# A change to a kernel

A Trainium2 kernel in Tile. Each change is traced through the code before it is run; then its result is given, and at the end why.

## The inputs

From the reference program:

~~~python
D_MODEL = 1024
BATCH = 1
SEQ = 512
DEPTH = 2
DEC_BATCH = 8
DEC_SEQ = 8
PAST_LEN = 2048
PAGE_SIZE = 128
N_A_LAYERS = DEPTH // 2
N_B_LAYERS = DEPTH - N_A_LAYERS
EXPAND = 2
D_INNER = EXPAND * D_MODEL
A_HEAD_K = 128
A_HEADS = D_INNER // A_HEAD_K
A_HEAD_V = D_INNER // A_HEADS
A_CHUNK = 32
B_HEAD_DIM = 64
B_HEADS = D_INNER // B_HEAD_DIM
B_KV_HEADS = B_HEADS // 8
B_GROUP = B_HEADS // B_KV_HEADS
WINDOW = 128
KV_WIDTH = 2 * B_KV_HEADS * B_HEAD_DIM
EPS = 1e-6
F32 = jnp.float32
kernel_name = 'yoco_hgrn2_swa_sink_step'
_drawn_inputs = setup_inputs
def setup_inputs(seed: int = 0) -> dict:
    key = jax.random.key(seed)
    ks = jax.random.split(key, 17)
    nrm = lambda k, shape, s=1.0: s * jax.random.normal(k, shape, F32)
    wb = min(WINDOW, PAST_LEN)
    return {
        'x_prompt': nrm(ks[0], (BATCH, SEQ, D_MODEL)),
        'x_sample': nrm(ks[1], (DEC_BATCH, DEC_SEQ, D_MODEL)),
        'state_hgrn': nrm(ks[2], (N_A_LAYERS, DEC_BATCH, A_HEADS, A_HEAD_K, A_HEAD_V), 0.3),
        'cache_kv_window': nrm(ks[3], (DEC_BATCH, wb, 2, B_KV_HEADS, B_HEAD_DIM)),
        'w_in_a': nrm(ks[4], (N_A_LAYERS, D_MODEL, 4 * D_INNER), D_MODEL ** -0.5),
        'w_out_a': nrm(ks[5], (N_A_LAYERS, D_INNER, D_MODEL), D_INNER ** -0.5),
        'norm_a': 1.0 + nrm(ks[6], (N_A_LAYERS, D_MODEL), 0.02),
        'onorm_a': 1.0 + nrm(ks[7], (N_A_LAYERS, A_HEAD_V), 0.02),
        'lower_bounds_a': 1.0 + nrm(ks[8], (N_A_LAYERS, D_INNER), 0.5),
        'norm_kv': 1.0 + nrm(ks[9], (D_MODEL,), 0.02),
        'w_kv': nrm(ks[10], (D_MODEL, KV_WIDTH), D_MODEL ** -0.5),
        'w_in_b': nrm(ks[11], (N_B_LAYERS, D_MODEL, 2 * D_INNER), D_MODEL ** -0.5),
        'w_out_b': nrm(ks[12], (N_B_LAYERS, D_INNER, D_MODEL), D_INNER ** -0.5),
        'norm_b': 1.0 + nrm(ks[13], (N_B_LAYERS, D_MODEL), 0.02),
        'sinks_b': nrm(ks[14], (N_B_LAYERS, B_HEADS)),
        'norm_f': 1.0 + nrm(ks[15], (D_MODEL,), 0.02),
    }
def setup_inputs(seed=0):
    import zlib
    import numpy as np
    out = dict(_drawn_inputs(seed))
    spreads = {}
    factors = {'state_hgrn': 2.936,
     'onorm_a': 5.14,
     'norm_kv': 2.845,
     'norm_b': 8.0,
     'sinks_b': 7.788,
     'norm_f': 2.846}
    for name, (base, spread) in spreads.items():
        noise = np.random.default_rng([zlib.crc32(name.encode()), seed]).standard_normal(out[name].shape)
        drawn = base * np.exp(spread * noise) if base else spread * noise
        out[name] = jnp.asarray(drawn.astype(out[name].dtype))
    for name, factor in factors.items():
        out[name] = (out[name] * factor).astype(out[name].dtype)
    return out
~~~

## The kernel

This version passes the check below. Parts that the changes do not touch are left out, as marked.

~~~python
import math
from contextlib import ExitStack
import concourse.bass as bass
import concourse.tile as tile
from concourse import mybir
from concourse._compat import with_exitstack
from concourse.masks import make_identity
F32 = mybir.dt.float32
F32R = mybir.dt.float32r
I32 = mybir.dt.int32
U8 = mybir.dt.uint8
AF = mybir.ActivationFunctionType
ALU = mybir.AluOpType
PSUM = bass.MemoryType.PSUM
P = 128
D = 1024
KT = D // P
LP = 512
DB = 8
DL = 8
LS = DB * DL
T = LP + LS
HN = T // 2
DI = 2048
NH = 16
NC = LP // P
NHB = 32
HD = 64
NG = 4
EPS = 1e-6
# ... lines 31 to 36 stand in the diff
    return bass.AP(
        tensor=a.tensor,
        offset=a.offset + p0 * pd[0] + off,
        ap=[[pd[0], pd[1] if np_ is None else np_]] + [list(d) for d in dims],
    )
@with_exitstack
def yoco_kernel(
    ctx: ExitStack,
# ... lines 45 to 66 left out
    kvw_sample,
):
    nc = tc.nc
    act, dve, pool, pe, sp = nc.scalar, nc.vector, nc.gpsimd, nc.tensor, nc.sync
    act.preload_act_table_set("natural_log_exp_and_others")
# ... lines 72 to 83 stand in the diff
    dve.memset(ones, 1.0)
    eps_c = cst.tile([P, 1], F32, name="eps_c")
    dve.memset(eps_c, EPS)
    vecs = cst.tile([64, P], F32, name="vecs")
    dve.memset(vecs, 0.0)
    row = 0
    vcol = {}
    for name, ap, n in (
        ("norm_a", norm_a.rearrange("o (k p) -> (o k) p", p=P), KT),
        ("norm_kv", norm_kv.rearrange("(k p) -> k p", p=P), KT),
        ("norm_b", norm_b.rearrange("o (k p) -> (o k) p", p=P), KT),
        ("norm_f", norm_f.rearrange("(k p) -> k p", p=P), KT),
# ... lines 96 to 105 left out
    def vec(name, i):
        r, _ = vcol[name]
# ... lines 108 to 119 left out
    lndf = cst.tile([P, NH], F32, name="lndf")
# ... lines 121 to 138 left out
    with tc.tile_pool(name="mtp", bufs=1) as mtp:
# ... lines 140 to 155 left out
    bmask = cst.tile([P, DB], F32, name="bmask")
    bi = cst.tile([P, DB], I32, name="bi")
    pool.iota(bi, [[0, DB]], base=0, channel_multiplier=1)
    dve.tensor_scalar(bi, bi, 63, None, ALU.bitwise_and)
    dve.tensor_scalar(bi, bi, 3, None, ALU.logical_shift_right)
    dve.tensor_tensor(bmask, bi, ti[:, :DB], ALU.is_equal)
# ... lines 162 to 176 stand in the diff
        for n, (k, w, x) in enumerate(terms):
            for j in js:
                pe.matmul(
                    pm[:, j, :HN],
                    w[:, k * width + c0 : k * width + c0 + P],
                    x(k, j),
                    start=n == 0,
                    stop=n == len(terms) - 1,
                )
    def xview(t):
        return lambda k, j: t[:, k, j * HN : (j + 1) * HN]
    def ps2(pm):
        return pm[:, :, :HN]
    def s2(t):
        return t.rearrange("p (j n) -> p j n", j=2)
    with tc.tile_pool(name="start", bufs=1) as stp:
# ... lines 193 to 198 left out
        for i in range(5):
            n = P if i < 4 else LS
            xt = stp.tile([P, D], F32, name=f"xt{i}")
            src = x_prompt[0, i * P : (i + 1) * P, :] if i < 4 else x_sample.rearrange("b t d -> (b t) d")
# ... lines 203 to 208 left out
        act.activation(rst, ssq, AF.Ln, bias=eps_c, scale=1.0 / D)
        act.activation(rst, rst, AF.Exp, scale=-0.5)
        for k in range(KT):
            pt = misc(f"pt0_{k}")
# ... lines 213 to 215 left out
        pt = misc("pt0_s")
# ... lines 217 to 219 left out
        pb = main("pb0")
        diag = stp.tile([P, 5, P], F32, name="diag")
        for i in range(5):
            n = P if i < 4 else LS
            dve.tensor_scalar(diag[:n, i, :n], ident[:n, :n], rst[:n, i : i + 1], None, ALU.mult)
            pe.matmul(
                pb[:, i // 4, (i % 4) * P : (i % 4) * P + n], ones[:n, :], diag[:n, i, :n], start=True, stop=True
            )
        dve.tensor_copy(rbc[:, :LP], pb[:, 0, :])
        dve.tensor_copy(rbc[:, LP:], pb[:, 1, :LS])
        for k in range(KT):
            u = tmp0[k % 2]
# ... lines 232 to 282 stand in the diff
        r = slice(j * HN, (j + 1) * HN)
        for k in range(0, KT, 2):
            sq = pool_.tile([P, 2, HN], F32, tag="nsq", name=f"nsq_{name}{j}_{k}", bufs=2)
            act.activation(sq, hT[:, k : k + 2, r], AF.Square)
            for c in range(2):
                pe.matmul(pss[:, :HN], ones, sq[:, c, :], start=k + c == 0, stop=k + c == KT - 1)
        rt = pool_.tile([P, HN], F32, tag="nr", name=f"nr_{name}{j}", bufs=2)
        act.activation(rt, pss[:, :HN], AF.Ln, bias=eps_c, scale=1.0 / D)
        act.activation(rt, rt, AF.Exp, scale=-0.5)
        return rt
    def scaled(rt, gname, hi, lo, pool_, j):
        r = slice(j * HN, (j + 1) * HN)
# ... lines 295 to 299 left out
    with ExitStack() as actx:
        wk = actx.enter_context(tc.tile_pool(name="wk", bufs=1))
        ogp = actx.enter_context(tc.tile_pool(name="ogp", bufs=5))
        per = actx.enter_context(tc.tile_pool(name="per", bufs=1))
# ... lines 304 to 311 left out
        for i in range(2):
# ... lines 313 to 324 left out
            OFF.append(per.tile([P, 2, NC, 4], F32, name=f"OFF{i}"))
        def tt(name, tag="t", bufs=5):
            return wk.tile([P, T], F32, tag=tag, name=name, bufs=bufs)
        def log1pexp(ps, name):
            l = tt(f"l{name}")
            act.activation(s2(l), ps2(ps), AF.Abs)
            act.activation(l, l, AF.Exp, scale=-1.0)
            act.activation(l, l, AF.Ln, bias=1.0)
            return l
        def silu_arg(ps, name):
            l = log1pexp(ps, name)
            dve.scalar_tensor_tensor(s2(l), ps2(ps), 0.0, s2(l), ALU.min, ALU.subtract)
            act.activation(l, l, AF.Exp)
            return l
        def weights_in(h, part):
            c = part * DI + h * P
            return split_weights(w_in_a[0, :, c : c + P].rearrange("(k p) c -> p k c", p=P), f"a{h}_{part}")
        def head_main(h):
            st = {}
            KQ = wk.tile([P, 2, T], F32, tag="KQ", name=f"KQ{h}", bufs=2)
            NB = wk.tile([P, 2, T], F32, tag="NB", name=f"NB{h}", bufs=2)
            st["KQ"], st["NB"] = KQ, NB
# ... lines 347 to 358 stand in the diff
            lf = tt(f"lf{h}", tag="lf", bufs=1)
            dve.tensor_add(lf, l, ka)
            X = Xs[h % 2]
            X4 = X.rearrange("p (n j) -> p n j", j=4)
            L4 = lf.rearrange("p (n j) -> p n j", j=4)
            dve.tensor_scalar(X4[:, :, 2:4], L4[:, :, 2:4], -CLAMP, None, ALU.max)
            dve.tensor_add(X4[:, :, 3:4], X4[:, :, 3:4], X4[:, :, 2:3])
            dve.tensor_scalar(X4[:, :, 0:1], L4[:, :, 1:2], -1.0, CLAMP, ALU.mult, ALU.min)
            dve.tensor_tensor_scan(NB[:, 1, :], rmask, lf, 0.0, ALU.mult, ALU.add)
# ... lines 368 to 381 stand in the diff
            vt = wk.tile([P, NC, P], F32, tag="vt", name=f"vt{h}", bufs=2)
            act.copy(vt.rearrange("p c e -> p (c e)"), pvt)
            pvs = misc(f"pvs{h}")
            pe.transpose(pvs[:, 0:P], iT[:, LP:], ident)
            vsh = wk.tile([P, P], F32R, tag="vsh", name=f"vsh{h}", bufs=1)
            vsl = wk.tile([P, P], F32R, tag="vsl", name=f"vsl{h}", bufs=1)
            vs = wk.tile([LS, P], F32, tag="vs", name=f"vs{h}", bufs=2)
            act.copy(vsh, pvs[:, 0:P])
            act.copy(vs, pvs[:LS, 0:P])
            dve.tensor_tensor(vsl, pvs[:, 0:P], vsh.bitcast(F32), ALU.subtract)
            vbs = []
            for half in range(2):
                vb = []
                for nm, vv in (("h", vsh), ("l", vsl)):
                    t = wk.tile([P, 4, P], F32R, tag=f"vb{nm}{half}", name=f"vb{nm}{half}_{h}", bufs=1)
                    pool.tensor_tensor(
                        t,
                        view(vv.bitcast(F32), [[0, 4], [1, P]]),
                        view(bmask, [[1, 4], [0, P]], off=4 * half),
                        ALU.mult,
                    )
                    vb.append(t)
                vbs.append(vb)
            st["v"] = vt, vs, vbs
            w = weights_in(h, 3)
# ... lines 407 to 414 stand in the diff
            return view(t.rearrange("p a n -> p (a n)"), [[2 * h, nblk], [T + h, 2], [1, h]])
        def lref(t, h, nblk):
            return view(t.rearrange("p a n -> p (a n)"), [[2 * h, nblk], [T, 2], [0, h]], off=h - 1)
        def flat(t, h, nblk):
            return t[:, : 2 * h * nblk].rearrange("p (n s j) -> p n s j", s=2, j=h)
        def head_rec(h, st):
            KQ, NB, sg = st["KQ"], st["NB"], st["sg"]
            vt, vs, vbs = st["v"]
# ... lines 423 to 484 left out
            KL = wk.tile([P, 2, T], F32, tag="KL", name=f"KL{h}", bufs=1)
# ... lines 486 to 491 left out
            for c in range(NC):
                c0 = c * P
# ... lines 494 to 512 left out
            for hh, mu in ((8, m8u), (4, m4u), (0, mlu)):
                pl = misc(f"pl{hh}_{h}")
                for c in range(NC):
                    c0 = c * P
                    if hh:
                        lt, rt = Gs[hh][:, c0 : c0 + P], Gs[hh][:, c0 : c0 + P]
                    else:
                        lt, rt = KL[:, 0, c0 : c0 + P], KL[:, 1, c0 : c0 + P]
# ... lines 521 to 546 left out
            ks = wk.tile([P, P], F32R, tag="ks", name=f"ks{h}", bufs=1)
# ... lines 548 to 568 left out
            po = misc(f"poT{h}")
# ... lines 570 to 624 left out
            act.activation(sq, sq, AF.Exp, scale=-0.5)
            dve.scalar_tensor_tensor(osb, osb, vec("onorm", 0), sq, ALU.mult, ALU.mult)
            dve.tensor_mul(osb, osb, sg)
            oh = ogp.tile([P, T], F32R, tag="oh", name=f"oh{h}")
            ol = ogp.tile([P, T], F32R, tag="ol", name=f"ol{h}")
            act.copy(oh, osb)
            dve.tensor_tensor(ol, osb, oh.bitcast(F32), ALU.subtract)
            return oh, ol
        outs = []
        st = head_main(0)
        for h in range(NH):
            outs.append(head_rec(h, st))
# ... lines 637 to 646 stand in the diff
        dve.tensor_tensor(amask[:, 0, :], ti, si, ALU.is_lt)
        dve.tensor_tensor(amask[:, 1, :], ti, si, ALU.is_gt)
        dve.tensor_scalar(amask, amask, NEG, None, ALU.mult)
        smask = per.tile([P, 4, 192], F32, name="smask")
        tmpb = tc.tile_pool(name="tmpb", bufs=1)
# ... lines 652 to 655 left out
        for bp in range(1, 4):
            dve.tensor_copy(smask[:, bp, :P], smask[:, 0, :P])
# ... lines 658 to 665 left out
        for bp in range(4):
# ... lines 667 to 673 left out
        snk = per.tile([P, NHB], F32, name="snk")
        sp.dma_start(snk, bass.AP(tensor=sinks_b.tensor, offset=sinks_b.offset, ap=[[0, P], [1, NHB]]))
        nsnk = per.tile([P, NHB], F32, name="nsnk")
        dve.tensor_scalar(nsnk, snk, -1.0, None, ALU.mult)
        snr = per.tile([P, NG], F32, name="snr")
        nsnr = per.tile([P, NG], F32, name="nsnr")
# ... lines 680 to 683 left out
        dve.tensor_tensor(smk8, ph8, ti[:, :8], ALU.is_equal)
        s8 = per.tile([P, NG, 8], F32, name="s8")
        dve.tensor_tensor(s8, snk.rearrange("p (g h) -> p g h", h=8), view(smk8, [[0, NG], [1, 8]]), ALU.mult)
        dve.tensor_reduce(snr, s8, mybir.AxisListType.X, ALU.add)
# ... lines 688 to 694 stand in the diff
            kcT = per.tile([P, DB, P], F32, tag="kcT", name=f"kcT{c}", bufs=1)
            for b2 in range(2):
                pt = misc(f"pkc{c}_{b2}")
                for q in range(4):
                    pe.transpose(pt[:, q * P : (q + 1) * P], ck[:, b2 * 4 + q, :], ident)
                act.copy(kcT[:, 4 * b2 : 4 * b2 + 4, :], pt.rearrange("p (b s) -> p b s", b=4))
            return kcT, cv
        cache = load_cache(0)
# ... lines 703 to 705 left out
        KDh = per.tile([P, NG, LP], F32R, name="KDh")
        KDl = per.tile([P, NG, LP], F32R, name="KDl")
        Vh = per.tile([P, NC, 576], F32R, name="Vh")
        Vl = per.tile([P, NC, 576], F32R, name="Vl")
        for t in (Vh, Vl):
# ... lines 711 to 713 left out
        with tc.tile_pool(name="kvx", bufs=1) as kvx:
            kvo = kvx.tile([P, 512], F32, name="kvo")
            kvs = kvx.tile([LS, 512], F32, name="kvs")
            khi = kvx.tile([P, KT, T], F32R, name="khi")
            klo = kvx.tile([P, KT, T], F32R, name="klo")
            rts = []
            for j in range(2):
# ... lines 721 to 740 stand in the diff
                        r0 = slice(64 * gi, 64 * gi + 64)
                        for s in range(2):
                            o0 = slice(64 * s, 64 * s + 64)
                            act.copy(KDh[o0, g, :], kf[r0, :LP])
                        same, other = r0, slice(64 - 64 * gi, 128 - 64 * gi)
                        for o0 in (same, other):
                            dve.tensor_tensor(KDl[o0, g, :], kf[r0, :LP], KDh[r0, g, :].bitcast(F32), ALU.subtract)
                    act.copy(kS[:, c, :], kf[:, LP:])
                    pt = misc(f"pkw{c}")
                    pe.transpose(pt[:, :P], kf[:, LP - P : LP], ident)
                    pe.transpose(pt[:LS, P : 2 * P], kf[:, LP:], ident)
                    dve.tensor_copy(kvo[:, c * P : (c + 1) * P], pt[:, :P])
                    dve.tensor_copy(kvs[:, c * P : (c + 1) * P], pt[:LS, P : 2 * P])
                else:
                    g0 = 2 * (c - 2)
                    pt = misc(f"pvw{c}")
# ... lines 757 to 759 left out
                    for gi in range(2):
                        act.copy(Vh[:, :, (g0 + gi) * P + 64 : (g0 + gi + 1) * P], pt4[:, :, gi, :])
                        dve.tensor_tensor(
                            Vl[:, :, (g0 + gi) * P + 64 : (g0 + gi + 1) * P], pt4[:, :, gi, :], Vh[:, :, (g0 + gi) * P + 64 : (g0 + gi + 1) * P].bitcast(F32), ALU.subtract
                        )
                    dve.tensor_copy(kvo[:, c * P : (c + 1) * P], pt[:, 3 * P :])
                    pt2 = misc(f"pvs{c}")
                    pe.transpose(pt2[:LS, :P], kf[:, LP:], ident)
# ... lines 768 to 770 left out
            for bb in range(DB):
                sp.dma_start(co[bb, P - DL :, :], kvs[bb * DL : (bb + 1) * DL, :])
            for j in range(2):
                scaled(rts[j], "norm_b", xhi, xlo, kvx, j)
# ... lines 775 to 852 stand in the diff
                    bb = 2 * bp + e
                    rows = slice(64 * e, 64 * e + 64)
                    q = Qs[gr, bb, :, :].rearrange("p h i -> p (h i)")
                    pe.matmul(ps[rows, :P], q, kcT[gr, bb, :], start=True, stop=True)
                    pe.matmul(ps[rows, P:192], q, kS[gr, g // 2, :], start=True, stop=True)
                Pt = ab.tile([P, 192], F32, tag="Ps", name=f"P{nm}", bufs=2)
                st = ab.tile([P, 4], F32, tag="sts", name=f"st{nm}", bufs=2)
                dve.tensor_tensor_reduce(
                    Pt, ps[:, :192], smask[:, bp, :], 0.125, NEG, ALU.add, ALU.max, accum_out=st[:, 0:1]
                )
                dve.scalar_tensor_tensor(st[:, 0:1], st[:, 0:1], -1.0, nsnr[:, g : g + 1], ALU.mult, ALU.min)
                act.activation(st[:, 1:2], snr[:, g : g + 1], AF.Exp, bias=st[:, 0:1])
                act.activation(Pt, Pt, AF.Exp, bias=st[:, 0:1], accum_out=st[:, 2:3])
# ... lines 866 to 871 stand in the diff
                pT = ab.tile([P, 2, P], F32, tag="pT", name=f"pT{nm}", bufs=2)
                act.copy(pT[:, 0, :], pt[:, :P])
                act.copy(pT[:LS, 1, :], pt[:LS, P : 2 * P])
                for e in range(2):
                    bb = 2 * bp + e
                    o = po[:64, bb * 64 : bb * 64 + 64]
                    cs = slice(64 * (g % 2), 64 * (g % 2) + 64)
                    pe.matmul(o, cv[:, bb, cs], pT[:, 0, 64 * e : 64 * e + 64], start=True, stop=False)
# ... lines 880 to 885 stand in the diff
                    oS[64 * par : 64 * par + 64, :, :].rearrange("p m (b i) -> p m b i", i=8),
# ... lines 887 to 892 stand in the diff
            sgt = ab.tile([P, 2, LP], F32, tag="sgt", name=f"sgt{g}_{pp}", bufs=2)
# ... lines 894 to 964 stand in the diff
            r = slice(j * HN, (j + 1) * HN)
            rt = feature_norm("f", fp, j)
            for k in range(KT):
                dve.scalar_tensor_tensor(hT[:, k, r], hT[:, k, r], vec("norm_f", k), rt, ALU.mult, ALU.mult)
        for i in range(5):
            n = P if i < 4 else LS
            yt = fp.tile([P, D], F32, tag="yt", name=f"yt{i}", bufs=2)
            for half in range(2):
                pt = misc(f"py{i}_{half}")
                for q in range(4):
                    k = half * 4 + q
# ... lines 976 to 1005 left out
def kernel(**inputs):
# ... lines 1007 to 1013 left out
    for name in _INS:
        a = _np.ascontiguousarray(inputs[name])
        arrays[f"in_{name}_dram"] = a
        args.append(nc.dram_tensor(f"in_{name}_dram", a.shape, _mybir.dt.from_np(a.dtype), kind="ExternalInput").ap())
    for i, (shape, dtype) in enumerate(_OUTS):
        dt = _mybir.dt.from_np(_np.dtype(dtype))
        args.append(nc.dram_tensor(f"out_{i}_dram", shape, dt, kind="ExternalOutput").ap())
# ... lines 1021 to 1024 left out
~~~

## The check

Each version is built for the chip and then run in the instruction-level simulator with its race detector on. The run must end, and the outputs must be finite and agree with the reference within bounds. A version can fail by a data race, a semaphore race, a deadlock, NaN or inf, wrong values, a read of memory that it has not written, or a refusal by the build. The simulator fills memory that was never written with NaN and refuses most reads of bytes that still belong to an earlier tile. Tile gives a tile its slot at its first write; tiles of one tag take their slots in the order in which the code first writes them, while other ready work may be reordered; a deadlock over slots is found when the kernel is built.

## Change 1, to the kernel above

~~~diff
--- before.py
+++ after.py
@@ -31,6 +31,8 @@
 NEG = -1e30
 CLAMP = 28.0
 TINY = 2.0 ** -62
+LO_DVE = 3
+EARLY = 600
 def view(t, dims, off=0, p0=0, np_=None):
     a = t if isinstance(t, bass.AP) else t[:, :]
     pd = a.ap[0]
@@ -72,12 +74,17 @@
     cst = ctx.enter_context(tc.tile_pool(name="cst", bufs=1))
     wts = ctx.enter_context(tc.tile_pool(name="wts", bufs=2))
     res = ctx.enter_context(tc.tile_pool(name="res", bufs=1))
-    psm = ctx.enter_context(tc.tile_pool(name="psm", bufs=2, space=PSUM))
-    psx = ctx.enter_context(tc.tile_pool(name="psx", bufs=4, space=PSUM))
+    pactx = ctx.enter_context(ExitStack())
+    ps = {
+        "m": pactx.enter_context(tc.tile_pool(name="psm", bufs=2, space=PSUM)),
+        "x": pactx.enter_context(tc.tile_pool(name="psx", bufs=4, space=PSUM)),
+    }
     def misc(name):
-        return psx.tile([P, 512], F32, tag="x", name=name)
+        return ps["x"].tile([P, 512], F32, tag="x", name=name)
     def main(name):
-        return psm.tile([P, 2, 512], F32, tag="m", name=name)
+        return ps["m"].tile([P, 2, 512], F32, tag="m", name=name)
+    def half(name):
+        return ps["m"].tile([P, 512], F32, tag="m", name=name)
     ident = cst.tile([P, P], F32, name="ident")
     make_identity(nc, ident)
     ones = cst.tile([P, P], F32, name="ones")
@@ -162,15 +169,30 @@
     hT = res.tile([P, KT, T], F32, name="hT")
     xhi = res.tile([P, KT, T], F32R, name="xhi")
     xlo = res.tile([P, KT, T], F32R, name="xlo")
+    def early():
+        return tc.high_priority(offset=EARLY)
     def split_weights(src, name):
         n = src.shape[1] * src.shape[2]
-        raw = wts.tile([P, 1024], F32, tag="raw", name=f"raw_{name}")
+        raw = wts.tile([P, 1024], F32, tag="raw", name=f"raw_{name}", bufs=3)
         sp.dma_start(raw[:, :n].rearrange("p (a c) -> p a c", a=src.shape[1]), src)
         hi = wts.tile([P, 1024], F32R, tag="whi", name=f"whi_{name}")
         lo = wts.tile([P, 1024], F32R, tag="wlo", name=f"wlo_{name}")
         act.copy(hi[:, :n], raw[:, :n])
-        pool.tensor_tensor(lo[:, :n], raw[:, :n], hi[:, :n].bitcast(F32), ALU.subtract)
+        c = n * LO_DVE // 8
+        for eng, r in ((dve, slice(0, c)), (pool, slice(c, n))):
+            if r.start < r.stop:
+                eng.tensor_tensor(lo[:, r], raw[:, r], hi[:, r].bitcast(F32), ALU.subtract)
         return hi, lo
+    def product_half(pm, whi, wlo, x, j, width=P, c0=0, nk=KT):
+        terms = [(k, w, i) for w, i in ((whi, 0), (whi, 1), (wlo, 0)) for k in range(nk)]
+        for n, (k, w, i) in enumerate(terms):
+            pe.matmul(
+                pm[:, :HN],
+                w[:, k * width + c0 : k * width + c0 + P],
+                x(k)[i][:, j * HN : (j + 1) * HN],
+                start=n == 0,
+                stop=n == len(terms) - 1,
+            )
     def product(pm, whi, wlo, xh, xl, width=P, c0=0, js=(0, 1), kts=range(KT)):
         kts = list(kts)
         terms = [(k, w, x) for w, x in ((whi, xh), (whi, xl), (wlo, xh)) for k in kts]
@@ -232,51 +254,50 @@
             dve.scalar_tensor_tensor(u, hT[:, k, :], vec("norm_a", k), rbc, ALU.mult, ALU.mult)
             act.copy(xhi[:, k, :], u)
             dve.tensor_tensor(xlo[:, k, :], u, xhi[:, k, :].bitcast(F32), ALU.subtract)
-    def out_product(w_out, k0, oh, ol):
-        nk = len(oh)
+    def out_product(w_out, k0, ogs, halves=False):
+        nk = len(ogs)
         wd = 256 if nk > 2 else 512
         for mc in range(D // wd):
             src = w_out[0, k0 * P : (k0 + nk) * P, mc * wd : (mc + 1) * wd].rearrange("(k p) c -> p k c", p=P)
             whi, wlo = split_weights(src, f"o{k0}_{mc}")
             for c in range(wd // P):
                 m = mc * (wd // P) + c
+                if halves:
+                    for j in range(2):
+                        pm = half(f"po{k0}_{m}_{j}")
+                        product_half(pm, whi, wlo, lambda k: ogs[k], j, wd, c * P, nk)
+                        h1 = hT[:, m, j * HN : (j + 1) * HN]
+                        with early():
+                            dve.tensor_add(h1, h1, pm[:, :HN])
+                    continue
                 pm = main(f"po{k0}_{m}")
                 product(
                     pm,
                     whi,
                     wlo,
-                    lambda k, j: oh[k][:, j * HN : (j + 1) * HN],
-                    lambda k, j: ol[k][:, j * HN : (j + 1) * HN],
+                    lambda k, j: ogs[k][0][:, j * HN : (j + 1) * HN],
+                    lambda k, j: ogs[k][1][:, j * HN : (j + 1) * HN],
                     width=wd,
                     c0=c * P,
                     kts=range(nk),
                 )
                 h2 = s2(hT[:, m, :])
-                dve.tensor_add(h2, h2, ps2(pm))
-    def out_last(w_out, k0, oh, ol, after):
-        nk = len(oh)
+                with early():
+                    dve.tensor_add(h2, h2, ps2(pm))
+    def out_last(w_out, k0, ogs, after):
+        nk = len(ogs)
         wd = 1024 // nk
         ws = []
         for mc in range(D // wd):
             src = w_out[0, k0 * P : (k0 + nk) * P, mc * wd : (mc + 1) * wd].rearrange("(k p) c -> p k c", p=P)
             ws.append(split_weights(src, f"o{k0}_{mc}"))
         for j in range(2):
-            r = slice(j * HN, (j + 1) * HN)
-            for m0 in range(0, KT, 2):
-                pm = main(f"pz{k0}_{j}_{m0}")
-                for c in range(2):
-                    m = m0 + c
-                    whi, wlo = ws[m * P // wd]
-                    terms = [(k, w, x) for w, x in ((whi, oh), (whi, ol), (wlo, oh)) for k in range(nk)]
-                    for n, (k, w, x) in enumerate(terms):
-                        pe.matmul(
-                            pm[:, c, :HN],
-                            w[:, k * wd + m * P % wd : k * wd + m * P % wd + P],
-                            x[k][:, r],
-                            start=n == 0,
-                            stop=n == len(terms) - 1,
-                        )
-                dve.tensor_add(hT[:, m0 : m0 + 2, r], hT[:, m0 : m0 + 2, r], ps2(pm))
+            for m in range(KT):
+                pm = half(f"pz{k0}_{j}_{m}")
+                product_half(pm, *ws[m * P // wd], lambda k: ogs[k], j, wd, m * P % wd, nk)
+                h1 = hT[:, m, j * HN : (j + 1) * HN]
+                with early():
+                    dve.tensor_add(h1, h1, pm[:, :HN])
             after(j)
     def feature_norm(name, pool_, j):
         pss = misc(f"ss_{name}{j}")
@@ -347,12 +368,14 @@
             w = weights_in(h, 1)
             pf = main(f"pf{h}")
             product(pf, *w, xview(xhi), xview(xlo))
-            l = log1pexp(pf, f"f{h}")
-            ka = tt(f"ka{h}")
-            dve.scalar_tensor_tensor(s2(ka), ps2(pf), 0.0, s2(l), ALU.max, ALU.add)
+            with early():
+                l = log1pexp(pf, f"f{h}")
+                ka = tt(f"ka{h}")
+                dve.scalar_tensor_tensor(s2(ka), ps2(pf), 0.0, s2(l), ALU.max, ALU.add)
             act.activation(KQ[:, 0, :], ka, AF.Exp, bias=ln1m[:, h : h + 1], scale=-1.0)
-            dve.scalar_tensor_tensor(s2(l), ps2(pf), 0.0, s2(l), ALU.min, ALU.subtract)
-            act.activation(ka, l, AF.Abs, bias=lndf[:, h : h + 1])
+            with early():
+                dve.scalar_tensor_tensor(s2(l), ps2(pf), 0.0, s2(l), ALU.min, ALU.subtract)
+                act.activation(ka, l, AF.Abs, bias=lndf[:, h : h + 1])
             act.activation(ka, ka, AF.Exp, scale=-1.0)
             act.activation(ka, ka, AF.Ln, bias=1.0)
             dve.tensor_scalar(l, l, ln1m[:, h : h + 1], lnlb[:, h : h + 1], ALU.add, ALU.max)
@@ -368,14 +391,16 @@
             w = weights_in(h, 0)
             pq = main(f"pq{h}")
             product(pq, *w, xview(xhi), xview(xlo))
-            l = silu_arg(pq, f"q{h}")
-            dve.scalar_tensor_tensor(s2(KQ[:, 1, :]), ps2(pq), P ** -0.5, s2(l), ALU.mult, ALU.mult)
+            with early():
+                l = silu_arg(pq, f"q{h}")
+                dve.scalar_tensor_tensor(s2(KQ[:, 1, :]), ps2(pq), P ** -0.5, s2(l), ALU.mult, ALU.mult)
             w = weights_in(h, 2)
             pi = main(f"pi{h}")
             product(pi, *w, xview(xhi), xview(xlo))
             iT = wk.tile([P, T + LS], F32, tag="iT", name=f"iT{h}", bufs=1)
-            act.copy(s2(iT[:, :T]), ps2(pi))
-            dve.tensor_copy(iT[:, T:], pi[:, 1, LP - HN : HN])
+            with early():
+                act.copy(s2(iT[:, :T]), ps2(pi))
+                dve.tensor_copy(iT[:, T:], pi[:, 1, LP - HN : HN])
             pvt = misc(f"pvt{h}")
             for c in range(NC):
                 pe.transpose(pvt[:, c * P : (c + 1) * P], iT[:, c * P : (c + 1) * P], ident)
@@ -407,8 +432,9 @@
             pg = main(f"pg{h}")
             product(pg, *w, xview(xhi), xview(xlo))
             sg = tt(f"sg{h}", tag="sg", bufs=2)
-            l = silu_arg(pg, f"g{h}")
-            dve.tensor_mul(s2(sg), ps2(pg), s2(l))
+            with early():
+                l = silu_arg(pg, f"g{h}")
+                dve.tensor_mul(s2(sg), ps2(pg), s2(l))
             st["sg"] = sg
             return st
         def lvl(t, h, nblk):
@@ -637,10 +663,13 @@
             if h + 1 < NH:
                 st = head_main(h + 1)
             if h % 4 == 3 and h + 1 < NH:
-                out_product(w_out_a, h - 3, [o[0] for o in outs], [o[1] for o in outs])
+                out_product(w_out_a, h - 3, outs)
                 outs = []
-        out_product(w_out_a, NH - 4, [o[0] for o in outs[:3]], [o[1] for o in outs[:3]])
-        out_last(w_out_a, NH - 1, [outs[3][0]], [outs[3][1]], lambda j: None)
+        out_product(w_out_a, NH - 4, outs[:3])
+        pactx.close()
+        ps["m"] = ctx.enter_context(tc.tile_pool(name="psmb", bufs=3, space=PSUM))
+        ps["x"] = ctx.enter_context(tc.tile_pool(name="psxb", bufs=5, space=PSUM))
+        out_last(w_out_a, NH - 1, outs[3:], lambda j: None)
     with ExitStack() as bctx:
         per = bctx.enter_context(tc.tile_pool(name="perb", bufs=1))
         amask = per.tile([P, 2, P], F32, name="amask")
@@ -688,7 +717,7 @@
         dve.tensor_scalar(nsnr, snr, -1.0, None, ALU.mult)
         ckv = cache_kv_window.rearrange("b s k g d -> s b k (g d)")
         def load_cache(c):
-            ck = wts.tile([P, 1024], F32, tag="raw", name=f"ck{c}").rearrange("p (b n) -> p b n", b=DB)
+            ck = wts.tile([P, 1024], F32, tag="raw", name=f"ck{c}", bufs=3).rearrange("p (b n) -> p b n", b=DB)
             sp.dma_start(ck, ckv[:, :, 0, c * P : (c + 1) * P])
             cv = per.tile([P, DB, P], F32, tag="cv", name=f"cv{c}", bufs=1)
             sp.dma_start(cv, ckv[:, :, 1, c * P : (c + 1) * P])
@@ -721,20 +750,18 @@
                 rts.append(feature_norm("b", kvx, j))
                 scaled(rts[j], "norm_kv", khi, klo, kvx, j)
             kvw = [w_kv[:, c * P : (c + 1) * P].rearrange("(k p) c -> p k c", p=P) for c in range(4)]
-            ws = [split_weights(kvw[c], f"kv{c}") for c in range(2)]
-            pms = [main(f"pkv{c}") for c in range(2)]
-            for j in range(2):
-                for c in range(2):
-                    product(pms[c], *ws[c], xview(khi), xview(klo), js=(j,))
+            kfs = []
+            for c0 in range(0, 4, 2):
+                ws = [split_weights(kvw[c], f"kv{c}") for c in (c0, c0 + 1)]
+                kf = [kvx.tile([P, T], F32, tag=f"kf{c % 2}", name=f"kf{c}", bufs=2) for c in (c0, c0 + 1)]
+                for j in range(2):
+                    for c in range(2):
+                        pm = half(f"pkv{c0 + c}_{j}")
+                        product_half(pm, *ws[c], lambda k: (khi[:, k, :], klo[:, k, :]), j)
+                        act.copy(kf[c][:, j * HN : (j + 1) * HN], pm[:, :HN])
+                kfs += kf
             for c in range(4):
-                if c < 2:
-                    pm = pms[c]
-                else:
-                    w = split_weights(kvw[c], f"kv{c}")
-                    pm = main(f"pkv{c}")
-                    product(pm, *w, xview(khi), xview(klo))
-                kf = kvx.tile([P, T], F32, tag="kf", name=f"kf{c}", bufs=2)
-                act.copy(s2(kf), ps2(pm))
+                kf = kfs[c]
                 if c < 2:
                     for gi in range(2):
                         g = 2 * c + gi
@@ -775,78 +802,83 @@
         actx = bctx.enter_context(ExitStack())
         ab = actx.enter_context(tc.tile_pool(name="ab", bufs=1))
         ogp = actx.enter_context(tc.tile_pool(name="ogb", bufs=4))
-        def attend(g, pp, QS, sgt):
-            for n in range(NC):
-                nm = f"{g}_{pp}_{n}"
-                k0 = 1 if n == 0 else 0
-                wd = 2 - k0
-                Pt = ab.tile([P, 4, 2, P], F32, tag="P", name=f"P{nm}", bufs=2)
-                st = ab.tile([P, 16], F32, tag="st", name=f"st{nm}", bufs=3)
-                for pr in range(2):
-                    ps = misc(f"sc{nm}_{pr}").rearrange("p (h b s) -> p h b s", h=2, b=2)
-                    for par in range(2):
-                        a = pr * 2 + par
-                        o = ps[:, par, k0:, :]
-                        ks = slice((n - 1 + k0) * P, (n + 1) * P)
-                        lt = QS[pr][par][:, n * P : (n + 1) * P]
-                        pe.matmul(o, lt, KDh[:, g, ks], start=True, stop=False)
-                        pe.matmul(o, lt, KDl[:, g, ks], start=False, stop=True)
-                        dve.tensor_tensor_reduce(
-                            Pt[:, a, k0:, :],
-                            o,
-                            amask[:, k0:, :],
-                            0.125,
-                            NEG,
-                            ALU.add,
-                            ALU.max,
-                            accum_out=st[:, a : a + 1],
+        def scores(g, pp, n, QS):
+            nm = f"{g}_{pp}_{n}"
+            k0 = 1 if n == 0 else 0
+            Pt = ab.tile([P, 4, 2, P], F32, tag="P", name=f"P{nm}", bufs=2)
+            st = ab.tile([P, 16], F32, tag="st", name=f"st{nm}", bufs=3)
+            for pr in range(2):
+                sc = misc(f"sc{nm}_{pr}").rearrange("p (h b s) -> p h b s", h=2, b=2)
+                for par in range(2):
+                    a = pr * 2 + par
+                    o = sc[:, par, k0:, :]
+                    ks = slice((n - 1 + k0) * P, (n + 1) * P)
+                    lt = QS[pr][par][:, n * P : (n + 1) * P]
+                    pe.matmul(o, lt, KDh[:, g, ks], start=True, stop=False)
+                    pe.matmul(o, lt, KDl[:, g, ks], start=False, stop=True)
+                    dve.tensor_tensor_reduce(
+                        Pt[:, a, k0:, :],
+                        o,
+                        amask[:, k0:, :],
+                        0.125,
+                        NEG,
+                        ALU.add,
+                        ALU.max,
+                        accum_out=st[:, a : a + 1],
+                    )
+            hs = slice(8 * g + 4 * pp, 8 * g + 4 * pp + 4)
+            mx, es, sm = st[:, 0:4], st[:, 4:8], st[:, 8:12]
+            dve.scalar_tensor_tensor(mx, mx, -1.0, nsnk[:, hs], ALU.mult, ALU.min)
+            dve.tensor_add(es, snk[:, hs], mx)
+            act.activation(es, es, AF.Exp)
+            for a in range(4):
+                act.activation(
+                    Pt[:, a, k0:, :],
+                    Pt[:, a, k0:, :],
+                    AF.Exp,
+                    bias=st[:, a : a + 1],
+                    accum_out=st[:, 8 + a : 9 + a],
+                )
+            dve.tensor_add(sm, sm, es)
+            dve.reciprocal(sm, sm)
+            for a in range(4):
+                dve.tensor_scalar(Pt[:, a, k0:, :], Pt[:, a, k0:, :], st[:, 8 + a : 9 + a], None, ALU.mult)
+            return Pt
+        def weighted(g, pp, n, Pt, sgt):
+            nm = f"{g}_{pp}_{n}"
+            k0 = 1 if n == 0 else 0
+            parts = []
+            for kb in range(k0, 2):
+                pt = misc(f"ptr{nm}_{kb}")
+                for a in range(4):
+                    pr, par = a // 2, a % 2
+                    c0 = (par * 2 + pr) * P
+                    pe.transpose(pt[:, c0 : c0 + P], Pt[:, a, kb, :], ident)
+                ph = ab.tile([P, 512], F32R, tag="ph", name=f"ph{nm}_{kb}", bufs=2)
+                pl = ab.tile([P, 512], F32R, tag="pl", name=f"pl{nm}_{kb}", bufs=2)
+                act.copy(ph, pt)
+                dve.tensor_tensor(pl, pt, ph.bitcast(F32), ALU.subtract)
+                parts.append((kb, ph, pl))
+            pav = misc(f"pav{nm}")
+            for kb, ph, pl in parts:
+                blk = n - 1 + kb
+                for par in range(2):
+                    cols = slice(g * P + 64 - 64 * par, g * P + 192 - 64 * par)
+                    rs = slice(par * 256, par * 256 + 256)
+                    for q, (v, p_) in enumerate(((Vh, ph), (Vl, ph), (Vh, pl))):
+                        pe.matmul(
+                            pav[:, :256],
+                            v[:, blk, cols],
+                            p_[:, rs],
+                            start=kb == k0 and par == 0 and q == 0,
+                            stop=kb == 1 and par == 1 and q == 2,
                         )
-                hs = slice(8 * g + 4 * pp, 8 * g + 4 * pp + 4)
-                mx, es, sm = st[:, 0:4], st[:, 4:8], st[:, 8:12]
-                dve.scalar_tensor_tensor(mx, mx, -1.0, nsnk[:, hs], ALU.mult, ALU.min)
-                dve.tensor_add(es, snk[:, hs], mx)
-                act.activation(es, es, AF.Exp)
-                for a in range(4):
-                    act.activation(
-                        Pt[:, a, k0:, :],
-                        Pt[:, a, k0:, :],
-                        AF.Exp,
-                        bias=st[:, a : a + 1],
-                        accum_out=st[:, 8 + a : 9 + a],
-                    )
-                dve.tensor_add(sm, sm, es)
-                dve.reciprocal(sm, sm)
-                for a in range(4):
-                    dve.tensor_scalar(Pt[:, a, k0:, :], Pt[:, a, k0:, :], st[:, 8 + a : 9 + a], None, ALU.mult)
-                pav = misc(f"pav{nm}")
-                for kb in range(k0, 2):
-                    pt = misc(f"ptr{nm}_{kb}")
-                    for a in range(4):
-                        pr, par = a // 2, a % 2
-                        c0 = (par * 2 + pr) * P
-                        pe.transpose(pt[:, c0 : c0 + P], Pt[:, a, kb, :], ident)
-                    ph = ab.tile([P, 512], F32R, tag="ph", name=f"ph{nm}_{kb}", bufs=2)
-                    pl = ab.tile([P, 512], F32R, tag="pl", name=f"pl{nm}_{kb}", bufs=2)
-                    act.copy(ph, pt)
-                    dve.tensor_tensor(pl, pt, ph.bitcast(F32), ALU.subtract)
-                    blk = n - 1 + kb
-                    for par in range(2):
-                        cols = slice(g * P + 64 - 64 * par, g * P + 192 - 64 * par)
-                        rs = slice(par * 256, par * 256 + 256)
-                        for q, (v, p_) in enumerate(((Vh, ph), (Vl, ph), (Vh, pl))):
-                            pe.matmul(
-                                pav[:, :256],
-                                v[:, blk, cols],
-                                p_[:, rs],
-                                start=kb == k0 and par == 0 and q == 0,
-                                stop=kb == 1 and par == 1 and q == 2,
-                            )
-                r = slice(n * P, (n + 1) * P)
-                dve.tensor_mul(sgt[:, :, r], pav[:, :256].rearrange("p (a t) -> p a t", a=2), sgt[:, :, r])
+            r = slice(n * P, (n + 1) * P)
+            dve.tensor_mul(sgt[:, :, r], pav[:, :256].rearrange("p (a t) -> p a t", a=2), sgt[:, :, r])
         def attend_sample(g, Qs, kcT, cv):
             gr = slice(64 * (g % 2), 64 * (g % 2) + 64)
             po = misc(f"pso{g}")
-            for bp in range(4):
+            def first(bp):
                 nm = f"s{g}_{bp}"
                 ps = misc(f"sc{nm}")
                 for e in range(2):
@@ -866,6 +898,9 @@
                 dve.tensor_add(st[:, 2:3], st[:, 2:3], st[:, 1:2])
                 dve.reciprocal(st[:, 2:3], st[:, 2:3])
                 dve.tensor_scalar(Pt, Pt, st[:, 2:3], None, ALU.mult)
+                return Pt
+            def second(bp, Pt):
+                nm = f"s{g}_{bp}"
                 pt = misc(f"pt{nm}")
                 pe.transpose(pt[:, :P], Pt[:, :P], ident)
                 pe.transpose(pt[:LS, P : 2 * P], Pt[:, P:], ident)
@@ -880,6 +915,11 @@
                     pe.matmul(
                         o, vS[:, 64 * g : 64 * g + 64], pT[:LS, 1, 64 * e : 64 * e + 64], start=False, stop=True
                     )
+            pts = {0: first(0)}
+            for bp in range(4):
+                if bp < 3:
+                    pts[bp + 1] = first(bp + 1)
+                second(bp, pts.pop(bp))
             oS = ab.tile([P, 4, LS], F32, tag="oS", name=f"oS{g}", bufs=1)
             for par in range(2):
                 act.copy(
@@ -887,6 +927,8 @@
                     view(po[:64, :], [[16, 4], [64, 8], [1, 8]], off=8 * par),
                 )
             return oS
+        def bx(k):
+            return xhi[:, k, :], xlo[:, k, :]
         def queries(g, pp, Qs, sgS):
             gr = slice(64 * (g % 2), 64 * (g % 2) + 64)
             QS = []
@@ -894,71 +936,90 @@
             for pr in range(2):
                 m = 4 * g + 2 * pp + pr
                 w = split_weights(w_in_b[0, :, m * P : (m + 1) * P].rearrange("(k p) c -> p k c", p=P), f"bq{m}")
-                pm = main(f"pbq{m}")
-                product(pm, *w, xview(xhi), xview(xlo))
-                Q = []
-                for par in range(2):
-                    t = ab.tile([P, LP], F32R, tag=f"QS{pr}{par}", name=f"QS{m}_{par}", bufs=2)
-                    a = slice(64 * par, 64 * par + 64)
-                    o = slice(64 - 64 * par, 128 - 64 * par)
-                    for j, w_ in ((0, HN), (1, LP - HN)):
-                        cs = slice(j * HN, j * HN + w_)
-                        act.copy(t[a, cs], pm[a, j, :w_])
-                        dve.tensor_tensor(t[o, cs], pm[a, j, :w_], t[a, cs].bitcast(F32), ALU.subtract)
-                    Q.append(t)
-                    dve.tensor_copy(
-                        Qs[gr, :, 4 * pp + 2 * pr + par, :], pm[a, 1, LP - HN : HN].rearrange("p (b i) -> p b i", i=8)
-                    )
+                Q = [ab.tile([P, LP], F32R, tag=f"QS{pr}{par}", name=f"QS{m}_{par}", bufs=2) for par in range(2)]
+                for j in range(2):
+                    pm = half(f"pbq{m}_{j}")
+                    product_half(pm, *w, bx, j)
+                    n = min(HN, LP - j * HN)
+                    cs = slice(j * HN, j * HN + n)
+                    with early():
+                        for par in range(2):
+                            a = slice(64 * par, 64 * par + 64)
+                            o = slice(64 - 64 * par, 128 - 64 * par)
+                            act.copy(Q[par][a, cs], pm[a, :n])
+                            dve.tensor_tensor(Q[par][o, cs], pm[a, :n], Q[par][a, cs].bitcast(F32), ALU.subtract)
+                            if j == 1:
+                                dve.tensor_copy(
+                                    Qs[gr, :, 4 * pp + 2 * pr + par, :],
+                                    pm[a, n:HN].rearrange("p (b i) -> p b i", i=8),
+                                )
                 QS.append(Q)
                 c = DI + m * P
                 w = split_weights(w_in_b[0, :, c : c + P].rearrange("(k p) c -> p k c", p=P), f"bg{m}")
-                pm = main(f"pbg{m}")
-                product(pm, *w, xview(xhi), xview(xlo))
-                l = ab.tile([P, T], F32, tag="lb", name=f"lb{m}", bufs=2)
-                act.activation(s2(l), ps2(pm), AF.Abs)
-                act.activation(l, l, AF.Exp, scale=-1.0)
-                act.activation(l, l, AF.Ln, bias=1.0)
-                dve.scalar_tensor_tensor(s2(l), ps2(pm), 0.0, s2(l), ALU.min, ALU.subtract)
-                act.activation(l, l, AF.Exp)
-                dve.tensor_mul(sgt[:, pr, :HN], pm[:, 0, :HN], l[:, :HN])
-                dve.tensor_mul(sgt[:, pr, HN:], pm[:, 1, : LP - HN], l[:, HN:LP])
-                dve.tensor_mul(sgS[:, 2 * pp + pr, :], pm[:, 1, LP - HN : HN], l[:, LP:])
+                for j in range(2):
+                    pm = half(f"pbg{m}_{j}")
+                    product_half(pm, *w, bx, j)
+                    n = min(HN, LP - j * HN)
+                    with early():
+                        act.copy(sgt[:, pr, j * HN : j * HN + n], pm[:, :n])
+                        if j == 1:
+                            dve.tensor_copy(sgS[:, 2 * pp + pr, :], pm[:, n:HN])
+            silu(sgt, ab.tile([P, 2, LP], F32, tag="lb", name=f"lb{g}_{pp}", bufs=1))
+            if pp == 1:
+                silu(sgS, ab.tile([P, 4, LS], F32, tag="oS", name=f"lbs{g}", bufs=1))
             return QS, sgt
+        def silu(x, l):
+            act.activation(l, x, AF.Abs)
+            act.activation(l, l, AF.Exp, scale=-1.0)
+            act.activation(l, l, AF.Ln, bias=1.0)
+            dve.scalar_tensor_tensor(l, x, 0.0, l, ALU.min, ALU.subtract)
+            act.activation(l, l, AF.Exp)
+            dve.tensor_mul(x, x, l)
         def new_group(g):
             Qs = ab.tile([P, DB, 8, DL], F32, tag="Qs", name=f"Qs{g}", bufs=2)
             sgS = ab.tile([P, 4, LS], F32, tag="sgS", name=f"sgS{g}", bufs=2)
             return Qs, sgS
-        grp = new_group(0)
-        cur = queries(0, 0, *grp)
-        heads = []
-        for i in range(2 * NG):
-            g, pp = i // 2, i % 2
-            QS, sgt = cur
-            attend(g, pp, QS, sgt)
+        def split_out(heads, g, pp, sgt):
             for pr in range(2):
                 oh = ogp.tile([P, T], F32R, tag="oh", name=f"ohb{g}_{pp}_{pr}")
                 ol = ogp.tile([P, T], F32R, tag="ol", name=f"olb{g}_{pp}_{pr}")
                 act.copy(oh[:, :LP], sgt[:, pr, :])
                 dve.tensor_tensor(ol[:, :LP], sgt[:, pr, :], oh[:, :LP].bitcast(F32), ALU.subtract)
                 heads.append((oh, ol))
-            if pp == 1:
-                Qs, sgS = grp
-                oS = attend_sample(g, Qs, *cache)
-                dve.tensor_mul(oS, oS, sgS)
-                for q, (oh, ol) in enumerate(heads):
-                    act.copy(oh[:, LP:], oS[:, q, :])
-                    dve.tensor_tensor(ol[:, LP:], oS[:, q, :], oh[:, LP:].bitcast(F32), ALU.subtract)
-                if g == 1:
-                    cache = load_cache(1)
+        def finish_sample(g, heads, Qs, sgS):
+            oS = attend_sample(g, Qs, *cache)
+            dve.tensor_mul(oS, oS, sgS)
+            for q, (oh, ol) in enumerate(heads):
+                act.copy(oh[:, LP:], oS[:, q, :])
+                dve.tensor_tensor(ol[:, LP:], oS[:, q, :], oh[:, LP:].bitcast(F32), ALU.subtract)
+        grp = new_group(0)
+        cur = queries(0, 0, *grp)
+        Ps = {0: scores(0, 0, 0, cur[0])}
+        heads = []
+        for i in range(2 * NG):
+            g, pp = i // 2, i % 2
+            QS, sgt = cur
+            for n in range(NC):
+                if n + 1 < NC:
+                    Ps[n + 1] = scores(g, pp, n + 1, QS)
+                weighted(g, pp, n, Ps.pop(n), sgt)
+            split_out(heads, g, pp, sgt)
+            old = grp
             if i + 1 < 2 * NG:
                 if pp == 1:
                     grp = new_group(g + 1)
                 cur = queries((i + 1) // 2, (i + 1) % 2, *grp)
-            if pp == 1 and g + 1 < NG:
-                out_product(w_out_b, 4 * g, [h[0] for h in heads], [h[1] for h in heads])
-                heads = []
-        out_product(w_out_b, 4 * NG - 4, [h[0] for h in heads[:2]], [h[1] for h in heads[:2]])
-        out_last(w_out_b, 4 * NG - 2, [h[0] for h in heads[2:]], [h[1] for h in heads[2:]], lambda j: None)
+                Ps = {0: scores((i + 1) // 2, (i + 1) % 2, 0, cur[0])}
+            if pp == 1:
+                if g == NG - 1:
+                    out_product(w_out_b, 4 * g, heads[:2], True)
+                finish_sample(g, heads, *old)
+                if g == 1:
+                    cache = load_cache(1)
+                if g < NG - 1:
+                    out_product(w_out_b, 4 * g, heads, True)
+                    heads = []
+        out_last(w_out_b, 4 * NG - 2, heads[2:], lambda j: None)
         actx.close()
         fp = bctx.enter_context(tc.tile_pool(name="fp", bufs=1))
         for j in range(2):
~~~

### Trace

1. The diff, in order.
 - Constants `LO_DVE = 3` and `EARLY = 600`.
 - PSUM pools move under `pactx`, with a dict `ps` and a new one-bank allocator `half`.
 - `split_weights`: tag `raw` goes to 3 bufs, and the `lo` subtract is split between DVE and Pool. `early()` and `product_half` are new.
 - `out_product` takes pairs and gains a `halves` form. `out_last` uses `half`.
 - `head_main`: PSUM evacuations are wrapped in `early()`.
 - End of phase A: `pactx.close()`, then pools `psmb` (3) and `psxb` (5).
 - `load_cache`: `raw` with 3 bufs.
 - KV projection: one-bank halves, tags `kf0`/`kf1` with 2 bufs each.
 - `attend` becomes `scores` plus `weighted`. `attend_sample` becomes `first`/`second`.
 - `queries` uses halves, with a separate `silu` on SBUF.
 - The main loop of phase B is reordered around `split_out`, `finish_sample` and `out_product`.

2. PSUM totals. Phase A has `main` [P, 2, 512] fp32, which is 4096 B or 2 banks, times 2, plus `misc` 1 bank times 4: 8 banks. Phase B has 3 × 1 + 5 × 1 = 8. A `main` call in phase B would make the tag 2 banks wide. The printed calls after `pactx.close()` are `out_last`, the KV loop, `queries` and `out_product(..., True)`, all on `half`. The last `main` user is `out_product(w_out_a, NH - 4, outs[:3])`, before the close.

3. Does the name `half` get overwritten before use? `for half in range(2)` in `head_main` is local to that function, which calls only `main` and `misc`. The one in the final `yt` loop is in the outer scope, but it runs after `out_last`, and `misc` is all it calls. The local `ps` in `first` does not reach the `ps` that `misc` closes over.

4. `split_weights` with n = 1024: c = 1024 * 3 // 8 = 384, so DVE covers 0:384 and Pool 384:1024. With nk = 3, wd = 256, n = 768, c = 288. The ranges are disjoint and cover n. All operands are SBUF, so Pool touches no PSUM.

5. `product_half` covers (whi, hi), (whi, lo), (wlo, hi) over k, `start` only at n == 0. Width is 288 fp32, 1152 B, inside one 2 KiB bank. In `out_last` nk = 1 gives wd = 1024 and one weight pair; nk = 2 gives wd = 512 and two pairs, equal to the 2 slots of `whi`/`wlo`. For m = 7, index 7 * 128 // 512 = 1 and offset 384, both right.

6. KV loop: c0 = 0 holds 2 weight pairs, writes `kf0` and `kf1` columns 0:288 and 288:576; c0 = 2 uses the second buffer of each tag. Four `kf` tiles live, 2 + 2 slots. No cycle arises.

7. `scores` pipelining on tag `P` with 2 bufs: at n = 0 `P0` is held and `P1` is written; `weighted(0)` releases `P0`; at n = 1 `P2` takes that slot. At n = 3 only `weighted` runs, then the next pair's `P0` is written. In `weighted`, `ph`/`pl` hold at most two blocks in 2 slots, and their matmuls follow without needing a third. `pav` is first written after the transposes, so misc use is at most 3 of 5 there.

8. `attend_sample`: `first(0)`, `first(1)`, `second(0)`, and so on up to `second(3)`. `Ps` has 2 slots and at most two tiles wait. `po` is held from `second(0)` on, leaving 4 misc slots for `ps` and `pt`. That closes.

9. `queries`: for j = 0, n = min(288, 512) = 288; for j = 1, n = min(288, 224) = 224, so columns 288:512 are prompt and `pm[:, 224:288]` are the 64 sample columns. `sgt` gets 0:288 and 288:512. `sgS` is complete at pp = 1, where `silu(sgS, ...)` runs. Its scratch `lbs{g}` shares tag `oS` with 1 buf; `oS{g}` is written later, in `finish_sample`, after `lbs{g}` has its last read, and `lbs{g+1}` comes after that.

10. Who writes the sample columns of the output heads? `split_out` allocates `oh`, `ol` as [P, T], T = 576, and writes only `oh[:, :LP]` and `ol[:, :LP]`, columns 0:512. Columns 512:576 are written by `act.copy(oh[:, LP:], oS[:, q, :])` and the matching `ol` subtract, both inside `finish_sample`.

11. The loop for i = 1, g = 0, pp = 1: `split_out` fills heads 2 and 3, `queries` for group 1 runs, `g == NG - 1` is false, `finish_sample` writes columns 512:576 of all four heads, then `out_product(w_out_b, 0, heads, True)` reads them. i = 5, g = 2 has the same order. Both are sound.

12. The loop for i = 7, g = 3, pp = 1: `split_out` fills heads 2 and 3, and `i + 1 < 2 * NG` is false. Then `if g == NG - 1: out_product(w_out_b, 4 * g, heads[:2], True)` comes before `finish_sample(g, heads, *old)`. With `halves` true, `for j in range(2)` runs both halves. At j = 1 `product_half` reads `x(k)[i][:, 288:576]` from heads 0 and 1. Columns 512:576 of these tiles have no writer yet: the only one is in the `finish_sample` call on the next line.

13. Could the scheduler order the write first? The read precedes the write in program order, so the dependency it records is write-after-read, holding `finish_sample` behind the matmuls. What lies there? The pool `ogb` has 4 bufs and tags `oh`, `ol`; group 3 takes slots that group 2's heads used, and those 64 columns still hold group 2's bytes. The old code ran the whole of `attend_sample` and both copies before any out product, so this order is new.

14. Remaining places. `new_group` uses 2 bufs, and `old` keeps group g's `Qs`, `sgS` while group g+1 is started: two live. `load_cache(1)` follows `finish_sample(1, ...)`, so `cache` is right for g = 0, 1 and then 2, 3. The SBUF total cannot be formed from the printed lines; `raw` grows 4096 B and `kf` 4608 B. The early close of PSUM pools while SBUF pools stay open involves a different memory, and psx closes before psm.

15. Weighing: nothing before phase B's last step is shown to fail. The read in step 12 happens on every schedule, with matmuls at j = 1 taking 64 columns of two head tiles, hi and lo, that still belong to group 2's tiles. The simulator should refuse that read before wrong sample rows could be compared. A build refusal over space stays possible but unsupported.

Verdict before the run: it reads memory that it has not written, or goes out of bounds (chance of passing: 3 in 100).

### Result

The version read memory that it had not written, or went out of bounds.

~~~text
RuntimeError: Attempt to read data for sbuf tensor ohb3_0_0_13760 (id: 1434) accessed memory that's potentially conflicting with
  - ohb2_0_0_12384 (line 984, id: 1318)
~~~

## Trying a fix

Step 12 found this fault. Its head 0 of group 3 is `ohb3_0_0_13760` (id 1434), the tile read; the unwritten columns 512:576 still belong to `ohb2_0_0_12384` (line 984, id 1318), group 2's head 0. `finish_sample` must precede that `out_product`.

~~~diff
--- before.py
+++ after.py
@@ -1012,7 +1012,7 @@
                 Ps = {0: scores((i + 1) // 2, (i + 1) % 2, 0, cur[0])}
             if pp == 1:
+                finish_sample(g, heads, *old)
                 if g == NG - 1:
                     out_product(w_out_b, 4 * g, heads[:2], True)
-                finish_sample(g, heads, *old)
                 if g == 1:
                     cache = load_cache(1)
~~~

All four heads of group 3 now get columns 512:576, hi and lo, before either product reads them, the order groups 0 to 2 already follow. Tile shapes and buffer counts stay the same. With nk = 2 the product needs two weight pairs in turn, then `out_last` holds two in two slots, so no cycle is expected. A second fault in the final norm or output, which the aborted run may have hidden, is the main remaining risk. Chance of passing: 90 in 100.

The patched version passed the check.

The run bears out the fault's cure: `finish_sample` now fills columns 512:576 of all four heads before the product that reads them; the patched version was not run on a chip. Only the j = 1 half of that call reads those columns, and only in heads 0 and 1; since one call covers both halves, the patch puts the j = 0 half behind `finish_sample` in program order as well.

## Why change 1 failed

The rule that decides comes from the description of the check: the simulator refuses most reads of bytes that still belong to an earlier tile, and the matmul read of step 12 is one of them. Before the change, `attend_sample` and the copy and subtract that write columns 512:576 of a group's heads stood ahead of that group's out products, so each read had its writer. A chip would be harmed, by the code: group 2's sample columns would enter `hT` in place of group 3's for two heads. That is not run.

The trace in hindsight. Steps 10 and 12 decided it, and step 13 rightly placed group 2's bytes in those slots. The SBUF total in step 14 could not be formed from the printed lines; the first result shows that the version was built and reached the read, which closes the doubt about a refusal over space. The patched version keeps the one-bank halves, the DVE and Pool split of `lo`, and `silu` on SBUF, and it passed.

To carry over. When a product is moved ahead of a step that fills part of its operand, check that every column the product reads has a writer in that tile before it, above all where halves (288:576) and writer ranges (0:512, 512:576) are cut at different columns.
